# A change to a kernel

A Trainium2 kernel in Tile. Each change is traced through the code before it is run; then its result is given, and at the end why.

## The inputs

From the reference program:

~~~python
D_MODEL = 2048
BATCH = 1
SEQ = 512
DEPTH = 1
CTX_LEN = 256
GRID_W = 64
EPS = 1e-6
GLA_HEADS = 4
GLA_DK = 256
GLA_DV = 512
GLA_KEY = GLA_HEADS * GLA_DK
GLA_VAL = GLA_HEADS * GLA_DV
GLA_RANK = 16
GLA_GATE_NORM = 16.0
GLA_CHUNK = 64
RNN_WIDTH = D_MODEL
RNN_BLOCKS = 16
RNN_BLOCK_W = RNN_WIDTH // RNN_BLOCKS
CONV_W = 4
CONV_PAD = (2, 1)
LRU_C = 8.0
IN_SIZES = (GLA_KEY, GLA_KEY, GLA_VAL, GLA_VAL, GLA_RANK, GLA_RANK, RNN_WIDTH, RNN_WIDTH, D_MODEL, D_MODEL)
D_IN = sum(IN_SIZES)
kernel_name = "hybrid_gla_rglru_parallel_prefix_block"
_drawn_inputs = setup_inputs
def setup_inputs(seed: int = 0) -> dict:
    key = jax.random.key(seed)
    ks = jax.random.split(key, 24)
    f32 = jnp.float32
    nrm = lambda k, shape, fan_in: jax.random.normal(k, shape, f32) * fan_in ** -0.5
    x = jax.random.normal(ks[0], (BATCH, SEQ, D_MODEL), f32)
    c = jax.random.normal(ks[1], (BATCH, D_MODEL), f32)
    ctx = jax.random.normal(ks[2], (BATCH, CTX_LEN, D_MODEL), f32)
    c_ctx = jax.random.normal(ks[3], (D_MODEL,), f32)
    w_ada = nrm(ks[4], (DEPTH, D_MODEL, 3 * D_MODEL), D_MODEL) * 0.5
    b_ada = 0.02 * jax.random.normal(ks[5], (DEPTH, 3 * D_MODEL), f32)
    g_norm = 1.0 + 0.05 * jax.random.normal(ks[6], (DEPTH, D_MODEL), f32)
    w_in = nrm(ks[7], (DEPTH, D_MODEL, D_IN), D_MODEL)
    w_gla_a = nrm(ks[8], (DEPTH, 2, GLA_RANK, GLA_KEY), GLA_RANK)
    b_gla_a = 0.5 * jax.random.normal(ks[9], (DEPTH, 2, GLA_KEY), f32)
    g_gla_out = 1.0 + 0.05 * jax.random.normal(ks[10], (DEPTH, GLA_DV), f32)
    w_conv = nrm(ks[11], (DEPTH, CONV_W, RNN_WIDTH), CONV_W)
    b_conv = 0.02 * jax.random.normal(ks[12], (DEPTH, RNN_WIDTH), f32)
    w_rg_a = nrm(ks[13], (DEPTH, 2, RNN_BLOCKS, RNN_BLOCK_W, RNN_BLOCK_W), RNN_BLOCK_W)
    b_rg_a = 0.1 * jax.random.normal(ks[14], (DEPTH, 2, RNN_WIDTH), f32)
    w_rg_x = nrm(ks[15], (DEPTH, 2, RNN_BLOCKS, RNN_BLOCK_W, RNN_BLOCK_W), RNN_BLOCK_W)
    b_rg_x = 0.1 * jax.random.normal(ks[16], (DEPTH, 2, RNN_WIDTH), f32)
    u = jax.random.uniform(ks[17], (DEPTH, 2, RNN_WIDTH), f32, minval=0.9, maxval=0.999)
    a0 = u ** (1.0 / LRU_C)
    lam = jnp.log(a0) - jnp.log1p(-a0)
    w_o_gla = nrm(ks[18], (DEPTH, GLA_VAL, D_MODEL), GLA_VAL)
    w_o_rnn = nrm(ks[19], (DEPTH, RNN_WIDTH, D_MODEL), RNN_WIDTH)
    b_merge = 0.1 * jax.random.normal(ks[20], (DEPTH, 2 * D_MODEL), f32)
    w_out = nrm(ks[21], (DEPTH, D_MODEL, D_MODEL), D_MODEL)
    g_final = 1.0 + 0.05 * jax.random.normal(ks[22], (D_MODEL,), f32)
    return {"x": x, "c": c, "ctx": ctx, "c_ctx": c_ctx, "w_ada": w_ada, "b_ada": b_ada, "g_norm": g_norm,
            "w_in": w_in, "w_gla_a": w_gla_a, "b_gla_a": b_gla_a, "g_gla_out": g_gla_out, "w_conv": w_conv,
            "b_conv": b_conv, "w_rg_a": w_rg_a, "b_rg_a": b_rg_a, "w_rg_x": w_rg_x, "b_rg_x": b_rg_x, "lam": lam,
            "w_o_gla": w_o_gla, "w_o_rnn": w_o_rnn, "b_merge": b_merge, "w_out": w_out, "g_final": g_final}
def setup_inputs(seed=0):
    import zlib
    import numpy as np
    out = dict(_drawn_inputs(seed))
    spreads = {}
    factors = {'g_norm': 2.753,
     'g_gla_out': 8.0,
     'b_rg_a': 8.0,
     'b_rg_x': 6.343,
     'b_merge': 4.399,
     'b_conv': 2.809}
    for name, (base, spread) in spreads.items():
        noise = np.random.default_rng([zlib.crc32(name.encode()), seed]).standard_normal(out[name].shape)
        drawn = base * np.exp(spread * noise) if base else spread * noise
        out[name] = __import__('jax').numpy.asarray(drawn.astype(out[name].dtype))
    for name, factor in factors.items():
        out[name] = (out[name] * factor).astype(out[name].dtype)
    return out
~~~

## The kernel

This version passes the check below. Parts that the changes do not touch are left out, as marked.

~~~python
import concourse.bass as bass
import concourse.tile as tile
from concourse import mybir
from concourse.masks import make_identity
F32 = mybir.dt.float32
F32R = mybir.dt.float32r
AF = mybir.ActivationFunctionType
ALU = mybir.AluOpType
PSUM = bass.MemoryType.PSUM
DRAM = bass.MemoryType.DRAM
P = 128
D = 2048
KT = 16
TX = 512
TC = 256
TA = TX + TC
EPS = 1e-6
WAIT = "wait"
PC_C, PC_CC, PC_SH, PC_SC, PC_GN = 0, 16, 32, 48, 64
# ... lines 20 to 22 left out
W_K01 = 0
# ... lines 24 to 35 left out
class Piece:
    def __init__(self, src, mm=None, post=None, conv=None, pre=None, n=1024):
        self.src, self.mm, self.post, self.conv, self.pre, self.n = src, mm, post, conv, pre, n
        self.hi = self.lo = self.raw = self.raws = self.before = None
class Kern:
    def __init__(self, tc, a, out):
        self.tc, self.nc, self.a, self.out = tc, tc.nc, a, out
        self.side = []
        self.pend = ()
        self.T = {"pe": 0.0, "dve": 0.0, "act": 0.0}
        self.rdy = {}
# ... lines 47 to 56 left out
        self.T[eng] = t + cost
        self.rdy[out.name] = t + cost + 0.1
    TABLE = {AF.Sigmoid: "sig", AF.Exp: "exp", AF.Tanh: "exp", AF.Sqrt: "sqrt", AF.Ln: "ln"}
    def act(self, out, in_, func=AF.Copy, **kw):
        t = self.TABLE.get(func, self.table)
        sw = 1.3 if t != self.table else 0.0
        self.table = t
        self._op("act", self._n(in_) / 1200.0 + 0.2 + sw, out, in_)
        if "accum_out" in kw:
            self.rdy[kw["accum_out"].name] = self.T["act"] + 0.1
        return self.nc.scalar.activation(out=out, in_=in_, func=func, **kw)
    def tt(self, out, in0, in1, op):
        self._op("dve", self._n(out) / 960.0 + 0.08, out, in0, in1)
        return self.nc.vector.tensor_tensor(out=out, in0=in0, in1=in1, op=op)
    def ts(self, out, in0, s1, s2=None, op0=ALU.mult, op1=None):
        self._op("dve", self._n(out) / 960.0 + 0.08, out, in0, s1)
        if op1 is None:
            return self.nc.vector.tensor_scalar(out=out, in0=in0, scalar1=s1, scalar2=None, op0=op0)
        return self.nc.vector.tensor_scalar(out=out, in0=in0, scalar1=s1, scalar2=s2, op0=op0, op1=op1)
# ... lines 76 to 83 left out
    def side_load(self, out, in_):
        self.rdy[out.name] = self.T["pe"] + 5.0
        self.nc.sync.dma_start(out=out, in_=in_)
    def dep(self, *tiles):
        return tuple(t.name for t in tiles)
    def hilo(self, hi, lo, src):
        self.act(hi, src)
        self.tt(lo, src, hi.bitcast(F32), ALU.subtract)
# ... lines 92 to 95 left out
    def mm3(self, out, w, x, start, stop):
        (wh, wl), (xh, xl) = w, x
        self.mm(out, wh, xh, start, False)
        self.mm(out, wh, xl, False, False)
        self.mm(out, wl, xh, False, stop)
    def rstd(self, out, ss, n, tmp):
        v, y = tmp[:, 0], tmp[:, 1]
        self.ts(v, ss, 1.0 / n, EPS, ALU.mult, ALU.add)
        self.act(y, v, AF.Sqrt)
        self.nc.vector.reciprocal(out=y, in_=y)
        self.tt(out, y, y, ALU.mult)
        self.tt(out, out, v, ALU.mult)
        self.ts(out, out, -0.5, 1.5, ALU.mult, ALU.add)
        self.tt(out, out, y, ALU.mult)
    def load(self, p):
# ... lines 111 to 113 left out
        p.raw = raws[self.nraw % len(raws)].tile([P, 1024], F32, tag="raw", name="raw")
        self.nraw += 1
        self.nc.sync.dma_start(out=p.raw[:, 0:p.n], in_=p.src)
    def do_split(self, p):
        if p.conv:
            p.conv(p.raw)
        else:
            p.hi = self.ring.tile([P, 1024], F32R, tag="whi", name="whi")
            p.lo = self.ring.tile([P, 1024], F32R, tag="wlo", name="wlo")
            self.hilo(p.hi[:, 0:p.n], p.lo[:, 0:p.n], p.raw[:, 0:p.n])
    def run_side(self, force=False, lim=3.0):
        T = self.T
        while self.side:
            if not force:
                if max(T["dve"], T["act"]) - T["pe"] > lim:
                    return
                if any(self.rdy.get(n, 0.0) > T["pe"] for n in self.pend):
                    return
            try:
                r = next(self.side[0])
            except StopIteration:
                self.side.pop(0)
                self.pend = ()
                continue
            if r == WAIT:
                return
# ... lines 140 to 145 stand in the diff
            self.run_side(True)
    def flush_side(self):
        while self.side:
            self.run_side(True)
    def run(self, pieces):
        n = len(pieces)
        nl = ns = 0
        real = [i for i, p in enumerate(pieces) if p.mm]
        for j, i in enumerate(real):
            target = real[min(j + 2, len(real) - 1)] + 1
            if j + 2 >= len(real):
                target = n
            while ns < target:
                while nl < min(n, ns + 1):
# ... lines 160 to 163 left out
            while nl < n and nl - ns < len(pieces[nl].raws or self.raws):
# ... lines 165 to 169 left out
            for _ in p.mm(p.hi, p.lo) or ():
# ... lines 171 to 174 left out
    def g_feat(self, w0, evac, ctx, pre=None):
        st = {}
        ps = []
        def mk(pi):
            def mm(hi, lo):
                if pi == 0:
                    st["x"] = [self.px.tile([P, 512], F32, tag="px", name="px") for _ in range(2)]
                    if ctx:
                        st["c"] = self.pc.tile([P, 2, 256], F32, tag="pc", name="pc")
                h = hi.rearrange("p (k c) -> p k c", c=256)
                l = lo.rearrange("p (k c) -> p k c", c=256)
                for seg in ((0, 1) if ctx else (0,)):
                    for kk in range(4):
                        if kk or seg:
# ... lines 189 to 204 left out
    def g_tok(self, w0, evac):
        st = {}
        ps = []
        def mk(pi):
            def mm(hi, lo):
                if pi == 0:
                    st["x"] = [self.px.tile([P, 2, 256], F32, tag="px", name="px") for _ in range(2)]
                    st["c"] = self.pc.tile([P, 2, 256], F32, tag="pc", name="pc")
                h = hi.rearrange("p (k c) -> p k c", c=256)
                l = lo.rearrange("p (k c) -> p k c", c=256)
                for seg in range(3):
                    for kk in range(4):
                        if kk or seg:
                            yield
                        k = pi * 4 + kk
                        for j in range(2):
                            if seg < 2:
                                o, t0, xh, xl = st["x"][seg], (2 * seg + j) * P, self.xhi, self.xlo
                            else:
                                o, t0, xh, xl = st["c"], j * P, self.chi, self.clo
                            self.mm3(o[:, j, :], (xh[:, k, t0:t0 + P], xl[:, k, t0:t0 + P]),
                                     (h[:, kk, :], l[:, kk, :]), k == 0 and j == 0, k == KT - 1)
            return mm
        for pi in range(4):
            ps.append(Piece(self.a["w"][w0 + pi], mk(pi), (lambda: evac(st["c"], *st["x"])) if pi == 3 else None))
        return ps
    def build(self):
        tc, nc, a = self.tc, self.nc, self.a
        pools = {}
        def open_pool(name, **kw):
            cm = tc.tile_pool(name=name, **kw)
            pools[name] = cm
            return cm.__enter__()
        def close_pool(name):
            pools.pop(name).__exit__(None, None, None)
        self.open_pool, self.close_pool = open_pool, close_pool
        dram = open_pool("dram", bufs=1, space=DRAM)
        const = open_pool("const", bufs=1)
        raw = open_pool("raw", bufs=2)
        self.raws, self.nraw = [raw] * 2, 0
        self.ring = open_pool("ring", bufs=3)
        xp = open_pool("xp", bufs=1)
        self.px = open_pool("px", bufs=4, space=PSUM)
        self.pc = open_pool("pc", bufs=2, space=PSUM)
        self.ps = open_pool("ps", bufs=1, space=PSUM)
        self.kS = dram.tile([8, P, TA], F32, tag="kS", name="kS")
        self.vS = dram.tile([4, P, 6, 512], F32, tag="vS", name="vS")
        self.yS = dram.tile([8, P, 2, 512], F32, tag="yS", name="yS")
        self.oS = dram.tile([8, P, 2, 512], F32, tag="oS", name="oS")
        self.gS = dram.tile([32, P, 512], F32, tag="gS", name="gS")
# ... lines 255 to 269 stand in the diff
        cpool = open_pool("cx", bufs=1)
# ... lines 271 to 283 stand in the diff
                self.evac_k(0)(ct, kx[ct], kc[ct // 2][:, ct % 2, :])
        pcs = self.la_pieces()
        pcs[0].before = to_rnn
        main = []
        for j in range(8):
            main += self.g_feat(W_R + 4 * j, self.evac_r(j), True)
            main += self.g_feat(W_GR + 4 * j, self.evac_gr(j), False)
            if j < 7:
                main += self.g_tok(W_V + 4 * j, self.evac_v(j))
        for j in range(2):
            main += self.g_feat(W_K23 + 4 * j, self.evac_k(2 + j), True)
        main += self.g_tok(W_V + 28, self.evac_v(7))
        gp = self.gate_pieces()
        mixed = []
        for i, p in enumerate(main):
            mixed.append(p)
            if i >= 8 and gp:
                mixed.append(gp.pop(0))
        first += pcs + mixed + gp
        def to_gla():
            self.flush_side()
            close_pool("rnn")
            close_pool("cx")
            self.st = open_pool("st", bufs=3)
            self.gl = open_pool("gla", bufs=1)
            self.side.append(self.gla_all())
        main = []
        pg = [self.g_feat(W_M8 + 4 * j, self.evac_m(2 * j), False) for j in range(16)]
# ... lines 312 to 319 stand in the diff
        def swap():
            self.flush_side()
            close_pool("gla")
            self.yp = yp = open_pool("yp", bufs=1)
            self.m1 = yp.tile([P, KT, 512], F32, tag="m1", name="m1")
            R["y"] = [yp.tile([P, KT, 512], F32R, tag=t, name=t) for t in ("yhi", "ylo")]
        def swap_x():
            R["o"] = [xp.tile([P, KT, 512], F32R, tag=t, name=n) for t, n in (("xhi", "ohi"), ("xlo", "olo"))]
        def swap_m():
            self.mhi, self.mlo = [self.yp.tile([P, KT, 512], F32R, tag=t, name=n)
                                  for t, n in (("yhi", "mhi"), ("ylo", "mlo"))]
        def conv(r, i):
            def f(raw):
                hi, lo = R[r]
                self.hilo(hi[:, 2 * i:2 * i + 2, :].rearrange("p a t -> p (a t)"),
                          lo[:, 2 * i:2 * i + 2, :].rearrange("p a t -> p (a t)"), raw)
# ... lines 336 to 338 left out
        cy = [Piece(flat(self.yS, i), conv=conv("y", i), pre=swap if i == 0 else None) for i in range(8)]
        co = [Piece(flat(self.oS, i), conv=conv("o", i), pre=swap_x if i == 0 else None) for i in range(8)]
        n = len(main) - 8
        for i in range(8):
            main.insert(n + 2 * i + 1, cy[i])
        for j in range(8):
            g = self.g_out(W_OR + 4 * j, R, "y", self.evac_or(j))
            if j == 0:
                main += g
            else:
                main += [x for i in range(4) for x in ([g[i], co.pop(0)] if co else [g[i]])]
        for j in range(8):
            g = self.g_out(W_OG + 4 * j, R, "o", self.evac_og(j))
            if j == 0:
                p0 = g[0].mm
                g[0].mm = lambda hi, lo: (swap_m(), p0(hi, lo))[1]
            main += g
        self.xp = xp
        for j in range(4):
            main += self.g_final(j)
        self.run(first + main)
        self.flush_side()
        for n in list(pools)[::-1]:
            close_pool(n)
# ... lines 363 to 383 stand in the diff
        lam = par[:, PC_LAM:PC_LAM + 32]
        e, z, z2, w = (sp.tile([P, 32], F32, name=f"cp{i}") for i in range(4))
        self.act(e, lam, AF.Abs)
        self.act(e, e, AF.Exp, scale=-1.0)
        self.ts(z, e, 2.0, None, ALU.add)
        nc.vector.reciprocal(out=z, in_=z)
        self.tt(z, z, e, ALU.mult)
        self.tt(z2, z, z, ALU.mult)
        nc.vector.memset(w, 1.0 / 17)
        for m in (15, 13, 11, 9, 7, 5, 3, 1):
            self.tt(w, w, z2, ALU.mult)
            self.ts(w, w, 1.0 / m, None, ALU.add)
        self.tt(w, w, z, ALU.mult)
        self.ts(z, lam, -1.0, 0.0, ALU.mult, ALU.max)
        self.stt(w, w, 2.0, z, ALU.mult, ALU.add)
        self.ts(self.cp, w, -8.0)
        ss = sp.tile([P, 6], F32, name="ss")
# ... lines 401 to 410 stand in the diff
            if i == 0:
                self.pa = self.ps.tile([4, 512], F32, tag="sa", name="pa")
            for kk in range(2):
                k = 2 * i + kk
                for j, w_ in enumerate((hi, lo)):
                    self.mm(self.pa, S[:, k, :], w_[:, kk * 512:(kk + 1) * 512], k == 0 and j == 0, k == KT - 1 and j == 1)
            if i == 7:
# ... lines 418 to 431 stand in the diff
            for i in range(n):
                nc.tensor.transpose(pt[:, i * P:(i + 1) * P], tok[4 * s + i][:, k * P:(k + 1) * P], self.ident)
            m, b = AB[:, k, 0, s:s + 1], AB[:, k, 1, s:s + 1]
            hf = sp.tile([P, 512], F32, tag="hf", name="hf", bufs=2)
            nn = n * P
# ... lines 437 to 483 stand in the diff
        for pi in range(2):
            def mm(hi, lo, pi=pi):
                if pi == 0:
                    st["x"] = self.px.tile([96, 512], F32, tag="px", name="px")
                    st["c"] = self.pc.tile([96, 256], F32, tag="pc", name="pc")
                h = hi[:, 0:768].rearrange("p (k c) -> p k c", c=96)
                l = lo[:, 0:768].rearrange("p (k c) -> p k c", c=96)
                for kk in range(8):
                    k = pi * 8 + kk
                    w = (h[:, kk, :], l[:, kk, :])
                    self.mm3(st["x"], w, (self.xhi[:, k, :], self.xlo[:, k, :]), k == 0, k == KT - 1)
                    self.mm3(st["c"], w, (self.chi[:, k, :], self.clo[:, k, :]), k == 0, k == KT - 1)
                    yield
            def post():
                for dst, src in ((self.lax[:, 0:TC], st["c"]), (self.lax[:, TC:TA], st["x"])):
                    self.act(dst, src)
                    self.tt(dst[64:96], src[64:96], dst[64:96].bitcast(F32), ALU.subtract)
            ps.append(Piece(self.a["wla"][pi], mm, post if pi == 1 else None, n=768))
        return ps
    def evac_k(self, h):
        def f(ct, x, c):
            kt = self.rp.tile([P, TA], F32, tag="stg", name="kt", bufs=2)
            self.act(kt[:, 0:TC], c, AF.Copy, scale=0.0625)
            self.act(kt[:, TC:TA], x, AF.Copy, scale=0.0625)
            self.nc.gpsimd.dma_start(out=self.kS[2 * h + ct], in_=kt)
        return f
    def evac_v(self, j):
        def f(c, x0, x1):
            h, o = j // 2, (j % 2) * 256
            for i, t in enumerate((c, x0, x1)):
                s = self.rp.tile([P, 2, 256], F32, tag="stg", name="vt", bufs=2)
                self.act(s, t)
                self.nc.gpsimd.dma_start(out=self.vS[h, :, 2 * i:2 * i + 2, o:o + 256], in_=s)
        return f
    def evac_r(self, j):
        def f(ct, x, c):
            self.need(lambda: self.conv_done >= 2 * j + ct - 2)
            xr = self.rp.tile([P, TA], F32, tag="xr", name="xr", bufs=3)
            self.act(xr[:, 0:TC], c)
            self.act(xr[:, TC:TA], x)
            self.xr[2 * j + ct] = xr
# ... lines 525 to 528 left out
        def f(ct, x, c):
            self.need(lambda: self.gr_done >= 2 * j + ct - 2)
            g = self.rp.tile([P, TX], F32, tag="gr", name="gr", bufs=3)
            self.act(g, x)
            self.gr[2 * j + ct] = g
            self.side.append(self.rnn_block(2 * j + ct))
        return f
    def rnn_block(self, b):
        nc, rp, par = self.nc, self.rp, self.par
# ... lines 538 to 561 left out
            pcx = self.ps.tile([P, 256], F32, tag="sb", name="rc")
# ... lines 563 to 608 left out
    def gate_pieces(self):
        out = []
        for hf in range(2):
            for k in range(KT):
                def conv(raw, hf=hf, k=k):
# ... lines 614 to 622 left out
    def gate_row(self, acc, hf):
        nc = self.nc
        for j in range(2):
            row = self.rp.tile([1, 512], F32, tag="grow", name="grow")
# ... lines 627 to 630 left out
            c0 = hf * 1024 + j * 512
# ... lines 632 to 635 left out
        def f(ct, x, c):
            if ct == 0:
                self.need(lambda: self.q_done >= h)
                self.qn = self.gl.tile([P, 2, TX], F32, tag="q", name="q")
            self.act(self.qn[:, ct, :], x)
            if ct == 1:
                self.qt[h] = self.qn
# ... lines 643 to 645 left out
        def f(ct, x, c):
            if j == 0 and ct == 0:
                self.need(lambda: self.heads_done >= h)
                self.sg[h] = self.gl.tile([P, 4, TX], F32, tag="sgg", name="sgg")
            e = 2 * j + ct
            s = self.sg[h][:, e, :]
            self.act(s, x, AF.Sigmoid)
            self.stt(s, x, self.par[:, PC_GO + e:PC_GO + e + 1], s, ALU.mult, ALU.mult)
        return f
    def evac_m(self, t):
        def f(ct, x, c):
            s = self.st.tile([P, 512], F32, tag="st", name="mst")
            self.act(s, x, AF.Sigmoid, bias=self.par[:, PC_BM + t + ct:PC_BM + t + ct + 1])
            self.nc.gpsimd.dma_start(out=self.gS[t + ct], in_=s)
# ... lines 660 to 668 left out
    def gla_z(self, h):
        nc, gl, par = self.nc, self.gl, self.par
# ... lines 671 to 678 left out
            pzc = self.ps.tile([P, 256], F32, tag="sb", name="pzc")
# ... lines 680 to 685 left out
    def gla_log(self, h):
        gl, Z = self.gl, self.Z
        Zf = Z.rearrange("p a t -> p (a t)")
        T = [gl.tile([P, 1024], F32, tag="s", name="lt", bufs=3) for _ in range(3)]
# ... lines 690 to 718 left out
    def gla_scores(self, h):
# ... lines 720 to 724 left out
        pcs = [self.pc.tile([P, 512], F32, tag="pc", name="pcs") for _ in range(2)]
        s_t = lambda: gl.tile([P, 2, TX], F32, tag="s", name="st", bufs=3)
        h_t = lambda: gl.tile([P, 2, TX], F32R, tag="h", name="ht", bufs=7)
        b4 = lambda t: t.rearrange("p a (c t) -> p a c t", t=P)
        cpv = lambda o, i: nc.vector.tensor_copy(out=o, in_=i)
        S = {}
        def views(d):
            cz = Z[:, 2 * d:2 * d + 2, :]
            return b4(cz), cz[:, :, TC:TA], (P - 1 if d == 0 else 0)
        def make_ctx(d):
            c4, cx, last = views(d)
            Bt = c4[:, :, :, last]
            eB = self.sm.tile([P, 2, 6], F32, tag="eB", name="eB")
            self.act(eB, Bt, AF.Exp, scale=0.0625)
            q1 = s_t()
# ... lines 740 to 746 left out
            if d == 0:
# ... lines 748 to 753 left out
                self.tt(bl[:, :, 0], Bt[:, :, 0], Bt[:, :, 1], ALU.add)
                cpv(bl[:, :, 1], Bt[:, :, 1])
            else:
                cpv(pre[:, :, 2:3], X(3))
                self.tt(pre[:, :, 1:2], X(3), X(2), ALU.mult)
                self.tt(pre[:, :, 0:1], pre[:, :, 1:2], X(1), ALU.mult)
                cpv(fa[:, :, 1:2], X(2))
                self.tt(fa[:, :, 0:1], X(1), X(2), ALU.mult)
                cpv(fb[:, :, 0:1], X(1))
                self.tt(bl[:, :, 1], Bt[:, :, 0], Bt[:, :, 1], ALU.add)
                cpv(bl[:, :, 0], Bt[:, :, 0])
            self.T["dve"] += 1.0
            yield 0
            kc = s_t()[:, :, 0:TC]
            self.tt(b4(kc), bl.unsqueeze(3).to_broadcast([P, 2, 2, P]), c4[:, :, 0:2, :], ALU.subtract)
# ... lines 769 to 780 stand in the diff
            q1, fa, fb = S["q1"]
            qa = s_t()
            o, i = (1, 3) if d == 0 else (0, 0)
# ... lines 784 to 797 stand in the diff
            for s in range(2):
                for dt in range(2):
                    w = (kch[:, dt, s * P:(s + 1) * P], kch[:, dt, TC + s * P:TC + (s + 1) * P])
                    self.mm3(pcs[s], w, (q3h[:, dt, :], q3l[:, dt, :]), d == 0 and dt == 0, d == 1 and dt == 1)
        def make_k(d):
            c4, cx, last = views(d)
            k1 = s_t()
            self.tt(b4(k1), c4[:, :, 2:6, last:last + 1].to_broadcast([P, 2, 4, P]), b4(cx), ALU.subtract)
            self.act(k1, k1, AF.Exp, scale=0.0625)
# ... lines 807 to 813 stand in the diff
            G = s_t()
# ... lines 815 to 827 stand in the diff
            qah, qal, qb = S["q"]
            pa = self.ps.tile([P, 512], F32, tag="sa", name="pa_")
            pb = self.ps.tile([P, 512], F32, tag="sb", name="pb_")
            ka, kb, kl = (0, 1, 2) if d == 0 else (3, 2, 1)
            kw = lambda dt, j: (k1h[:, dt, j * P:(j + 1) * P], k1l[:, dt, j * P:(j + 1) * P])
            for dt in range(2):
                self.mm3(pa[:, 0:384], kw(dt, ka), (qah[:, dt, 0:384], qal[:, dt, 0:384]), dt == 0, dt == 1)
            for dt in range(2):
                self.mm3(pb[:, 0:256], kw(dt, kb), (qb[:, dt, 0:256], qb[:, dt, 256:512]), dt == 0, dt == 1)
            for dt in range(2):
                self.mm3(pb[:, 256:512], kw(dt, kl), (qah[:, dt, 256:512], qal[:, dt, 256:512]), False, dt == 1)
            if d == 0:
                dst = ((2, 128, 512, pa[:, 0:384]), (3, 256, 512, pb[:, 0:256]), (4, 384, 512, pb[:, 384:512]))
            else:
                dst = ((5, 0, 384, pa[:, 0:384]), (4, 0, 256, pb[:, 0:256]), (3, 0, 128, pb[:, 384:512]))
            for j, t0, t1, src in dst:
# ... lines 844 to 850 stand in the diff
        def mm_diag(d):
            qdh, qdl, _ = S["qd"]
            kdh, kdl = S["kd"]
            pd = [self.ps.tile([P, 2, 256], F32, tag=t, name="pd") for t in ("sa", "sb")]
            for j in range(4):
                w0 = min(j, 2) * P
                for dt in range(2):
                    self.mm3(pd[j // 2][:, j % 2, :], (kdh[:, dt, j * P:(j + 1) * P], kdl[:, dt, j * P:(j + 1) * P]),
                             (qdh[:, dt, w0:w0 + 256], qdl[:, dt, w0:w0 + 256]), dt == 0 and j % 2 == 0, dt == 1)
            m = gl.tile([P, 4, P], F32, tag="dg", name="dg") if d == 0 else \
                s_t().rearrange("p a t -> p (a t)")[:, 0:512].rearrange("p (j t) -> p j t", t=P)
# ... lines 862 to 867 left out
            S["m", d] = m
        for d in range(2):
            yield from make_ctx(d)
            yield 0
            if d == 1:
                yield self.dep(*S["kd"])
                mm_diag(0)
                yield 0
                if h < 3:
                    yield from self.gla_up(h + 1)
            yield from make_q(d)
# ... lines 879 to 916 stand in the diff
        v = self.v
        log = self.gla_log(h + 1) if h < 3 else iter(())
        po = [self.pc.tile([P, 512], F32, tag="pc", name="po"), self.pc.tile([P, 512], F32, tag="pc", name="po"),
              self.ps.tile([P, 512], F32, tag="sa", name="po"), self.ps.tile([P, 512], F32, tag="sb", name="po")]
        ss = self.sm.tile([P, 4], F32, tag="oss", name="oss")
        rs = self.sm.tile([P, 4], F32, tag="ors", name="ors")
        tmp = self.sm.tile([P, 2, 4], F32, tag="otmp", name="otmp")
        for t in range(4):
            yield self.dep(Ah, Al, *v[2])
# ... lines 926 to 945 stand in the diff
            yield 0
        for i in range(2):
            nc.gpsimd.dma_start(out=self.oS[2 * h + i].rearrange("p a t -> p (a t)"),
                                in_=sgg[:, 2 * i:2 * i + 2, :].rearrange("p a t -> p (a t)"))
        self.heads_done = h + 1
        yield from log
    def g_out(self, w0, R, r, evac):
        st = {}
        ps = []
        for pi in range(4):
            def mm(hi, lo, pi=pi):
                if pi == 0:
                    st["x"] = [self.px.tile([P, 512], F32, tag="px", name="px") for _ in range(2)]
                act = R[r]
                h = hi.rearrange("p (k c) -> p k c", c=256)
                l = lo.rearrange("p (k c) -> p k c", c=256)
                for kk in range(4):
                    if kk:
                        yield
                    k = pi * 4 + kk
                    for ct in range(2):
                        self.mm3(st["x"][ct], (h[:, kk, ct * P:(ct + 1) * P], l[:, kk, ct * P:(ct + 1) * P]),
                                 (act[0][:, k, :], act[1][:, k, :]), k == 0, k == KT - 1)
            def post():
                for ct in range(2):
                    evac(ct, st["x"][ct])
            ps.append(Piece(self.a["w"][w0 + pi], mm, post if pi == 3 else None))
        return ps
    def evac_or(self, j):
        def f(ct, x):
            t = 2 * j + ct
            s = self.st.tile([P, 512], F32, tag="st", name="gst")
            self.nc.gpsimd.dma_start(out=s, in_=self.gS[16 + t])
            self.tt(self.m1[:, t, :], x, s, ALU.mult)
        return f
    def evac_og(self, j):
        def f(ct, x):
            t = 2 * j + ct
            s = self.st.tile([P, 512], F32, tag="st", name="gst")
            self.nc.gpsimd.dma_start(out=s, in_=self.gS[t])
            self.tt(s, x, s, ALU.mult)
            m = self.m1[:, t, :]
            self.tt(m, m, s, ALU.add)
            self.hilo(self.mhi[:, t, :], self.mlo[:, t, :], m)
        return f
    def g_final(self, j):
        nc, a = self.nc, self.a
        st = {}
        ps = []
        def setup():
            self.xres = self.xp.tile([P, 4, D], F32, tag="xhi", name="xres")
            gv = self.xp.tile([P, 4, D], F32, tag="xlo", name="gv")
# ... lines 998 to 1012 left out
        def evac(t):
            c0 = j * 512
            xr = self.xres[:, t, c0:c0 + 512]
            y = self.st.tile([P, 512], F32, tag="st", name="yt")
# ... lines 1017 to 1020 left out
        held = []
        for pi in range(8):
            def mm(hi, lo, pi=pi):
                if pi == 0:
                    if j == 0:
                        setup()
                    if j % 2 == 0:
                        st["o"] = [self.px.tile([P, 512], F32, tag="px", name="px") for _ in range(4)]
                    else:
                        st["o"] = [self.pc.tile([P, 512], F32, tag="pc", name="px") for _ in range(2)] + \
                                  [self.ps.tile([P, 512], F32, tag=t, name="px") for t in ("sa", "sb")]
# ... lines 1032 to 1048 left out
    def finish(self, t):
        nc = self.nc
        s = self.sm.tile([P, 2], F32, tag="fs2", name="fs2")
        ss = self.sm.tile([P, 1], F32, tag="fss2", name="fss2")
        rs = self.sm.tile([P, 1], F32, tag="frs", name="frs")
        tmp = self.sm.tile([P, 2, 1], F32, tag="ftmp", name="ftmp")
        self.tt(s, self.fss[:, t, 0:2], self.fss[:, t, 2:4], ALU.add)
        self.tt(ss, s[:, 0:1], s[:, 1:2], ALU.add)
        self.rstd(rs, ss, D, tmp)
        for c0, c1 in ((0, 1280), (1280, D)):
            v = self.xres[:, t, c0:c1]
            if c0 == 0:
                self.ts(v, v, rs)
            else:
                self.act(v, v, AF.Copy, scale=rs)
            nc.sync.dma_start(out=self.out[t * P:(t + 1) * P, c0:c1], in_=v)
def pack(i):
# ... lines 1066 to 1080 left out
    ada = f("w_ada")[0]
    ss = np.stack([ada[:, 2048:4096].reshape(D, 8, 256), ada[:, 0:2048].reshape(D, 8, 256)], axis=2).reshape(D, 4096)
# ... lines 1083 to 1096 left out
    par = np.concatenate([
# ... lines 1098 to 1102 left out
    pair = np.array([[1, 0], [1, 0], [0, 1], [0, 1]], np.float32)
# ... lines 1104 to 1122 left out
~~~

## The check

Each version is built for the chip and then run in the instruction-level simulator with its race detector on. The run must end, and the outputs must be finite and agree with the reference within bounds. A version can fail by a data race, a semaphore race, a deadlock, NaN or inf, wrong values, a read of memory that it has not written, or a refusal by the build. The simulator fills memory that was never written with NaN and refuses most reads of bytes that still belong to an earlier tile. Tile gives a tile its slot at its first write; tiles of one tag take their slots in the order in which the code first writes them, while other ready work may be reordered; a deadlock over slots is found when the kernel is built.

## Change 1, to the kernel above

~~~diff
--- before.py
+++ after.py
@@ -140,6 +140,15 @@
             self.pend = r or ()
             if force:
                 return
+    @staticmethod
+    def zipg(*gens):
+        gens = list(gens)
+        while gens:
+            for g in list(gens):
+                try:
+                    yield next(g)
+                except StopIteration:
+                    gens.remove(g)
     def need(self, done):
         while not done():
             assert self.side
@@ -255,15 +264,11 @@
         self.rS = dram.tile([1, D], F32, tag="rS", name="rS")
         self.par = const.tile([P, NPAR], F32, name="par")
         self.ident = const.tile([P, P], F32, name="ident")
-        self.mask = const.tile([P, 384], F32, name="mask")
         self.ones = const.tile([P, 1], F32, name="ones")
         self.cp = const.tile([P, 32], F32, name="cp")
-        self.lax = const.tile([96, TA], F32R, name="lax")
         self.sm = open_pool("sm", bufs=2)
         nc.sync.dma_start(out=self.par, in_=a["par"])
         make_identity(nc, self.ident)
-        nc.gpsimd.memset(self.mask, 1.0)
-        nc.gpsimd.memset(self.mask.rearrange("p (b t) -> p b t", t=P)[:, :, 0:1], 0.0)
         nc.gpsimd.memset(self.ones, 1.0)
         self.xhi = xp.tile([P, KT, TX], F32R, tag="xhi", name="xhi")
         self.xlo = xp.tile([P, KT, TX], F32R, tag="xlo", name="xlo")
@@ -271,13 +276,19 @@
         self.chi = cpool.tile([P, KT, TC], F32R, tag="chi", name="chi")
         self.clo = cpool.tile([P, KT, TC], F32R, tag="clo", name="clo")
         sp = open_pool("start", bufs=1)
-        kx, kc, first = self.start(sp)
+        kx, kc, first, finish = self.start(sp)
         more = [open_pool("raw0", bufs=3)] * 3 + [raw] * 2
         for p in first[:-6]:
             p.raws = more
         def to_rnn():
+            finish()
             close_pool("raw0")
             close_pool("start")
+            late = open_pool("late", bufs=1, side="right")
+            self.mask = late.tile([P, 384], F32, name="mask")
+            self.lax = late.tile([96, TA], F32R, name="lax")
+            nc.gpsimd.memset(self.mask, 1.0)
+            nc.gpsimd.memset(self.mask.rearrange("p (b t) -> p b t", t=P)[:, :, 0:1], 0.0)
             self.rp = open_pool("rnn", bufs=1)
             self.gacc = self.rp.tile([P, 1024], F32, tag="gacc", name="gacc")
             for ct in range(4):
@@ -312,8 +323,10 @@
         for h, n in enumerate((3, 3, 2, 8)):
             main += self.g_feat(W_Q + 4 * h, self.evac_q(h), False)
             for j in range(2):
+                main += pg.pop(0)
+            for j in range(2):
                 main += self.g_feat(W_G + 4 * (2 * h + j), self.evac_g(h, j), False)
-            for j in range(n):
+            for j in range(n - 2):
                 main += pg.pop(0)
         main[0].before = to_gla
         R = {}
@@ -363,21 +376,19 @@
     def start(self, sp):
         nc, a = self.nc, self.a
         par = self.par
-        tok = [sp.tile([P, D], F32, name=f"tok{i}") for i in range(6)]
-        for i in range(6):
-            src = a["x"][i * P:(i + 1) * P, :] if i < 4 else a["ctx"][(i - 4) * P:(i - 3) * P, :]
-            nc.scalar.dma_start(out=tok[i], in_=src)
         sg = sp.tile([P, 2, 16], F32, name="sg")
         self.cs = self.sm.tile([P, 2, 16], F32, name="cs", bufs=1)
         S = sp.tile([P, KT, 4], F32R, name="S")
         cin = par[:, PC_C:PC_C + 32].rearrange("p (s k) -> p s k", s=2)
         self.act(sg, cin, AF.Sigmoid)
+        tok = [sp.tile([P, D], F32, name=f"tok{i}") for i in range(6)]
+        for i in range(6):
+            src = a["x"][i * P:(i + 1) * P, :] if i < 4 else a["ctx"][(i - 4) * P:(i - 3) * P, :]
+            nc.scalar.dma_start(out=tok[i], in_=src)
         self.tt(self.cs, sg, cin, ALU.mult)
         for s in range(2):
             self.act(S[:, :, 2 * s], self.cs[:, s, :])
             self.tt(S[:, :, 2 * s + 1], self.cs[:, s, :], S[:, :, 2 * s].bitcast(F32), ALU.subtract)
-        pair = sp.tile([4, 2], F32, name="pair")
-        nc.sync.dma_start(out=pair, in_=a["pair"])
         sc1 = sp.tile([P, 16], F32, name="sc1")
         self.ts(sc1, par[:, PC_SC:PC_SC + 16], 1.0, None, ALU.add)
         AB = sp.tile([P, KT, 2, 2], F32, name="AB")
@@ -401,10 +412,10 @@
         rs = sp.tile([P, 6], F32, name="rs")
         tmp = sp.tile([P, 2, 6], F32, name="rtmp")
         junk = self.xlo[:, 0:4, :].rearrange("p k t -> p (k t)")
-        def scale_rows():
-            self.rstd(rs, ss, D, tmp)
-            for i in range(6):
-                self.ts(tok[i], tok[i], rs[:, i:i + 1])
+        def norm(i):
+            self.act(junk, tok[i], AF.Square, accum_out=ss[:, i:i + 1])
+            self.rstd(rs[:, i:i + 1], ss[:, i:i + 1], D, tmp[:, :, i:i + 1])
+            self.ts(tok[i], tok[i], rs[:, i:i + 1])
         kx = [None] * 4
         kc = [None] * 2
         def ada(i, hi, lo):
@@ -418,14 +429,17 @@
                 self.row = sp.tile([4, 512], F32, tag="row", name="row")
                 self.act(self.row, self.pa)
         def mod(b):
-            pm = self.ps.tile([P, 4, 2], F32, tag="sb", name="pm")
+            pm = self.ps.tile([P, 4, 4], F32, tag="sb", name="pm")
             for j in range(4):
-                nc.tensor.matmul(pm[:, j, :], lhsT=self.row[:, j * P:(j + 1) * P], rhs=pair, start=True, stop=True,
-                                 skip_group_check=True)
+                nc.tensor.transpose(pm[:, j, :], self.row[:, j * P:(j + 1) * P], self.ident[0:4, 0:4])
+            ms = sp.tile([P, 4, 4], F32, tag="ms", name="ms")
+            m2 = sp.tile([P, 4, 2], F32, tag="m2", name="m2")
+            self.act(ms, pm)
+            self.tt(m2, ms[:, :, 0::2], ms[:, :, 1::2], ALU.add)
             for kk in range(2):
                 k = 2 * b + kk
-                self.ts(AB[:, k, 0, :], pm[:, kk, :], sc1[:, k:k + 1], par[:, PC_GN + k:PC_GN + k + 1], ALU.add, ALU.mult)
-                self.ts(AB[:, k, 1, :], pm[:, 2 + kk, :], par[:, PC_SH + k:PC_SH + k + 1], None, ALU.add)
+                self.ts(AB[:, k, 0, :], m2[:, kk, :], sc1[:, k:k + 1], par[:, PC_GN + k:PC_GN + k + 1], ALU.add, ALU.mult)
+                self.ts(AB[:, k, 1, :], m2[:, 2 + kk, :], par[:, PC_SH + k:PC_SH + k + 1], None, ALU.add)
         def trans(k, s):
             n, hi, lo = ((4, self.xhi, self.xlo), (2, self.chi, self.clo))[s]
             pt = self.ps.tile([P, 512], F32, tag="sb", name="pt")
@@ -437,47 +451,57 @@
             self.act(hi[:, k, :], pt[:, 0:nn], AF.Identity, scale=m, bias=b)
             self.ts(hf[:, 0:nn], pt[:, 0:nn], m, b, ALU.mult, ALU.add)
             self.tt(lo[:, k, :], hf[:, 0:nn], hi[:, k, :].bitcast(F32), ALU.subtract)
-        def k01(b, hi, lo):
-            if b == 0:
+        kw = {}
+        def k01_split(b):
+            def f(raw):
+                kw[b] = [sp.tile([P, 1024], F32R, tag=t, name=t) for t in ("khi", "klo")]
+                self.hilo(*kw[b], raw)
+            return f
+        def k01(b, part):
+            if b == 0 and part == 0:
                 for i in range(4):
                     kx[i] = self.px.tile([P, 512], F32, tag="px", name="px")
                 for i in range(2):
                     kc[i] = self.pc.tile([P, 2, 256], F32, tag="pc", name="pc")
-            for kk in range(2):
-                k = 2 * b + kk
-                for ct in range(4):
-                    c0 = kk * 512 + ct * P
-                    w_ = (hi[:, c0:c0 + P], lo[:, c0:c0 + P])
-                    self.mm3(kx[ct], w_, (self.xhi[:, k, :], self.xlo[:, k, :]), k == 0, k == KT - 1)
-                    self.mm3(kc[ct // 2][:, ct % 2, :], w_, (self.chi[:, k, :], self.clo[:, k, :]),
-                             k == 0 and ct % 2 == 0, k == KT - 1)
-        def step(b, i):
-            if b < 0:
-                return
-            if i == 0:
-                mod(b)
-            elif i < 5:
-                trans(2 * b + (i - 1) // 2, (i - 1) % 2)
+            hi, lo = kw[b]
+            kk, ct = part // 4, part % 4
+            k = 2 * b + kk
+            c0 = kk * 512 + ct * P
+            w_ = (hi[:, c0:c0 + P], lo[:, c0:c0 + P])
+            self.mm3(kx[ct], w_, (self.xhi[:, k, :], self.xlo[:, k, :]), k == 0, k == KT - 1)
+            self.mm3(kc[ct // 2][:, ct % 2, :], w_, (self.chi[:, k, :], self.clo[:, k, :]),
+                     k == 0 and ct % 2 == 0, k == KT - 1)
+        def step(b, i, f):
+            if b > 1 and i < 4:
+                k01(b - 2, 4 + i)
+            f()
+            if b > 0:
+                if i == 0:
+                    mod(b - 1)
+                elif i < 5:
+                    trans(2 * (b - 1) + (i - 1) // 2, (i - 1) % 2)
+                for part in ((), (), (), (), (), (0,), (1,), (2, 3))[i]:
+                    k01(b - 1, part)
         pcs = []
         for b in range(8):
             for i in range(8):
                 def mm(hi, lo, b=b, i=i):
-                    ada(i, hi, lo)
-                    step(b - 1, i)
-                    if b == 0:
-                        if i >= 2:
-                            self.act(junk, tok[i - 2], AF.Square, accum_out=ss[:, i - 2:i - 1])
-                        if i == 7:
-                            scale_rows()
+                    step(b, i, lambda: ada(i, hi, lo))
+                    if b == 0 and i > 1:
+                        norm(i - 2)
+                if i == 6 and b > 0:
+                    pcs.append(Piece(a["w"][W_K01 + b - 1], conv=k01_split(b - 1)))
                 pcs.append(Piece(a["wss"][b * 8 + i], mm))
-                if i == 5 and b > 0:
-                    pcs.append(Piece(a["w"][W_K01 + b - 1], lambda hi, lo, b=b - 1: k01(b, hi, lo)))
-        def last(hi, lo):
-            for i in range(5):
-                step(7, i)
-            k01(7, hi, lo)
-        pcs.append(Piece(a["w"][W_K01 + 7], last))
-        return kx, kc, pcs
+        last = []
+        pcs.append(Piece(a["w"][W_K01 + 7], conv=last.append))
+        def finish():
+            for i in range(8):
+                step(8, i, lambda: None)
+                if i == 3:
+                    k01_split(7)(last[0])
+            for i in range(4):
+                k01(7, 4 + i)
+        return kx, kc, pcs, finish
     def la_pieces(self):
         st = {}
         ps = []
@@ -769,12 +793,15 @@
             self.act(kc, kc, AF.Exp, scale=0.0625)
             q3 = s_t()
             self.tt(b4(q3), b4(q1), pre.unsqueeze(3).to_broadcast([P, 2, 4, P]), ALU.mult)
+            yield 0
             q3h, q3l = h_t(), h_t()
+            self.act(q3h, q3)
             self.tt(kc, kc, k[:, :, 0:TC], ALU.mult)
-            self.hilo(q3h, q3l, q3)
             yield 0
             kch = h_t()
-            self.hilo(kch[:, :, 0:TC], kch[:, :, TC:2 * TC], kc)
+            self.act(kch[:, :, 0:TC], kc)
+            self.tt(q3l, q3, q3h.bitcast(F32), ALU.subtract)
+            self.tt(kch[:, :, TC:2 * TC], kc, kch[:, :, 0:TC].bitcast(F32), ALU.subtract)
             S["ctx"] = q3h, q3l, kch
             S["q1"] = q1, fa, fb
         def make_q(d):
@@ -784,14 +811,16 @@
             self.tt(b4(qa)[:, :, 0:3, :], b4(q1)[:, :, o:o + 3, :],
                     fa[:, :, 0:3].unsqueeze(3).to_broadcast([P, 2, 3, P]), ALU.mult)
             nc.gpsimd.tensor_copy(out=qa[:, :, 384:512], in_=b4(q1)[:, :, i, :])
+            yield 0
             qbf = s_t()[:, :, 0:256]
             lo_b = 2 if d == 0 else 0
             self.tt(b4(qbf), b4(q1)[:, :, lo_b:lo_b + 2, :], fb.unsqueeze(3).to_broadcast([P, 2, 2, P]), ALU.mult)
-            qb = h_t()
-            self.hilo(qb[:, :, 0:256], qb[:, :, 256:512], qbf)
-            yield 0
-            qah, qal = h_t(), h_t()
-            self.hilo(qah, qal, qa)
+            qb, qah, qal = h_t(), h_t(), h_t()
+            self.act(qah, qa)
+            yield 0
+            self.act(qb[:, :, 0:256], qbf)
+            self.tt(qal, qa, qah.bitcast(F32), ALU.subtract)
+            self.tt(qb[:, :, 256:512], qbf, qb[:, :, 0:256].bitcast(F32), ALU.subtract)
             S["q"] = qah, qal, qb
         def mm_ctx(d):
             q3h, q3l, kch = S["ctx"]
@@ -807,7 +836,9 @@
             yield 0
             self.tt(k1, k1, k[:, :, TC:TA], ALU.mult)
             k1h, k1l = h_t(), h_t()
-            self.hilo(k1h, k1l, k1)
+            self.act(k1h, k1)
+            yield 0
+            self.tt(k1l, k1, k1h.bitcast(F32), ALU.subtract)
             S["k"] = k1h, k1l
         def make_qd(d):
             c4, cx, last = views(d)
@@ -815,13 +846,17 @@
             self.tt(b4(G), b4(cx), b4(cx)[:, :, :, 63:64].to_broadcast([P, 2, 4, P]), ALU.subtract)
             qd = s_t()
             self.act(qd, G, AF.Exp, scale=0.0625)
+            yield 0
             self.act(G, G, AF.Exp, scale=-0.0625)
-            yield 0
             self.tt(qd, qd, q, ALU.mult)
             if d == 1:
                 self.q_done = h + 1
+            yield 0
             qdh, qdl = h_t(), h_t()
-            self.hilo(qdh, qdl, qd)
+            self.act(qdh, qd)
+            self.tt(G, G, k[:, :, TC:TA], ALU.mult)
+            yield 0
+            self.tt(qdl, qd, qdh.bitcast(F32), ALU.subtract)
             S["qd"] = qdh, qdl, G
         def mm_blk(d):
             k1h, k1l = S["k"]
@@ -844,7 +879,6 @@
                 self.hilo(Ah[:, j, t0:t1], Al[:, j, t0:t1], src)
         def make_kd(d):
             G = S["qd"][2]
-            self.tt(G, G, k[:, :, TC:TA], ALU.mult)
             kdh, kdl = h_t(), h_t()
             self.hilo(kdh, kdl, G)
             S["kd"] = kdh, kdl
@@ -879,38 +913,45 @@
             yield self.dep(*S["ctx"])
             mm_ctx(d)
             yield 0
-            yield from make_k(d)
-            yield 0
-            yield from make_qd(d)
+            yield from self.zipg(make_k(d), make_qd(d))
             yield self.dep(*S["k"], *S["q"])
             mm_blk(d)
             yield 0
             make_kd(d)
             yield 0
+        v = []
+        vr = []
+        def load_v(i):
+            vr.append(s_t())
+            self.side_load(vr[i], self.vS[h, :, 2 * i:2 * i + 2, :])
+        load_v(0)
+        load_v(1)
         if h < 3:
             yield from self.gla_z(h + 1)
-        v = []
         def conv_v(i):
-            vr = s_t()
-            self.side_load(vr, self.vS[h, :, 2 * i:2 * i + 2, :])
-            yield self.dep(vr)
+            yield self.dep(vr[i])
             a_, b_ = h_t(), h_t()
-            self.hilo(a_, b_, vr)
+            self.hilo(a_, b_, vr[i])
             v.append((a_, b_))
         yield self.dep(*S["kd"])
         mm_diag(1)
         yield 0
         for s in range(2):
             self.hilo(Ah[:, s, :], Al[:, s, :], pcs[s])
+            yield 0
+        yield from conv_v(0)
+        load_v(2)
         yield 0
-        for i in range(3):
-            yield from conv_v(i)
-            yield 0
+        yield from conv_v(1)
+        yield 0
         m = S["m", 1]
         self.tt(m, m, S["m", 0], ALU.add)
         for j in range(4):
             self.hilo(Ah[:, 2 + j, j * P:(j + 1) * P], Al[:, 2 + j, j * P:(j + 1) * P], m[:, j, :])
+            yield 0
+        yield from conv_v(2)
         self.v = v
+        self.junk2 = S["m", 0].rearrange("p a t -> p (a t)")
     def gla_out(self, h):
         nc = self.nc
         Ah, Al = self.A
@@ -926,20 +967,26 @@
             for s in range(6):
                 self.mm3(po[t], (Ah[:, s, t * P:(t + 1) * P], Al[:, s, t * P:(t + 1) * P]),
                          (v[s // 2][0][:, s % 2, :], v[s // 2][1][:, s % 2, :]), s == 0, s == 5)
-            j = self.st.tile([P, 512], F32, tag="st", name="oj")
-            self.act(j, po[t], AF.Square, accum_out=ss[:, t:t + 1])
+            self.act(self.junk2, po[t], AF.Square, accum_out=ss[:, t:t + 1])
             next(log, None)
             yield 0
         self.rstd(rs, ss, 512, tmp)
         sgg = self.sg[h]
+        on = {}
+        def norm(t):
+            on[t] = self.st.tile([P, 512], F32, tag="st", name="on")
+            self.ts(on[t], po[t], rs[:, t:t + 1])
+        norm(0)
+        yield 0
         for t in range(4):
-            on = self.st.tile([P, 512], F32, tag="st", name="on")
-            self.ts(on, po[t], rs[:, t:t + 1])
+            if t < 3:
+                norm(t + 1)
             next(log, None)
-            yield self.dep(on)
+            yield self.dep(on[t])
             pt = (self.pc if t < 2 else self.ps).tile([P, 4, P], F32, tag=("pc", "pc", "sa", "sb")[t], name="pt")
             for e in range(4):
-                nc.tensor.transpose(pt[:, e, :], on[:, e * P:(e + 1) * P], self.ident)
+                self.rdy[pt.name] = self.T["pe"] = self.T["pe"] + 0.11
+                nc.tensor.transpose(pt[:, e, :], on[t][:, e * P:(e + 1) * P], self.ident)
             w = sgg[:, :, t * P:(t + 1) * P]
             self.tt(w, pt, w, ALU.mult)
             next(log, None)
~~~

### Trace

1. Hunks in order.
   - `zipg`: alternates generators.
   - `build`: mask and lax leave `const` for a right-side pool `late`; `finish()` heads `to_rnn`.
   - `main`: two m groups move between Q and G.
   - `start`: `sg` is computed before the tok loads; `pair` is dropped.
   - `norm(i)` replaces `scale_rows`.
   - `mod`: four transposes into `pm` [P,4,4] (tag sb), then `ms`, `m2`.
   - `k01`: conv pieces, new tags khi/klo, eight parts per block, and a deferred last block.
   - `make_ctx`, `make_q`, `make_k`, `make_qd`: hi and lo halves separated; `G*k` moves out of `make_kd`.
   - Scores tail: `load_v` prefetch on tag s; `junk2` aliases the dg tile.
   - `gla_out`: `on` is produced one step ahead on tag st.

2. `mod`. The rows of `pa` follow `S[:, k, 2s]` (hi) and `2s+1` (lo). The removed `pair` summed rows 0+1 and 2+3. `ms[:, :, 0::2]` plus `ms[:, :, 1::2]` gives the same sums at [j, s]. Each transpose takes [4,128] with a [4,4] identity and fills columns 4j..4j+3, so all 16 columns are written before `self.act(ms, pm)`. Does the next transpose destroy earlier columns? The Trainium skill's PSUM page says a first write clears bits, not data, and nothing accumulates here. The values agree.

3. `row` has one slot. It is written in `ada(·,7)` of block b-1 and read by `mod(b-1)` in step (b,0); its next write is at (b,7). `ada(b,0)` takes the `sa` slot after the copy to `row`. The order holds.

4. Is `kw[b-1]` written before part 0 uses it at (b,5)? The conv piece lies between (b,5) and (b,6), so by list order it comes too late. But `run` splits up to `real[j+2] + 1`, and conv pieces are absent from `real`. At mm (b,4) the target is (b,6)+1, which includes the conv, so `kw[b-1]` exists before (b,4).

5. Does that split overwrite khi while block b-2 still needs it? Parts 4..7 of b-2 run at (b,0)..(b,3). At (b,3) the target is (b,5)+1, which stops just short of the conv. Thus the new khi is first written after the last read in the code. Middle trip b=4: `kw[2]` ends at (4,3) and `kw[3]` begins before mm (4,4).

6. Parts: (b,5) does 0, (b,6) does 1, (b,7) does 2 and 3, and 4..7 come in the next block: all eight. Trans for k=2(b-1) and 2(b-1)+1 runs at i=1..4, before part 0. Start flags: at k=0, ct 0 and 2 start the banks of kc[0] and kc[1]; ct 1 and 3 find clear bits and overwrite. The accumulation is right.

7. Tail. `finish` runs `step(8, i, ...)`: k01(6,4..7) at i=0..3, mod(7), trans of 14 and 15, `k01_split(7)(last[0])` after k01(6,7), then parts 0..3 at i=5..7 and 4..7 in the closing loop. k=15 receives its stop. `to_rnn` calls `finish()` before closing `start` and before `evac_k` reads kx.

8. `last.append` keeps a raw tile alive while `run` counts its piece as split. Is its slot taken? The piece is among the last six of 72, so it is in `raw`, not `raw0`. `raw` has two slots: while this tile waits, la0 and la1 go through the other slot or wait. No load that `finish` depends on has to wait for this tile's slot, so no cycle forms. Where `before` is called is left out; the old `to_rnn` already had to follow the final start mm.

9. `norm(i)` runs at (0,2)..(0,7) for toks 0..5, each with its own column of ss, rs and tmp. The first trans is at (1,1), after all six. `junk` in xlo is later overwritten by trans, a tracked hazard.

10. Space in the start phase: raw 8192, ring 24576, xp 65536, cx 32768, tok 49152, khi/klo 8192, row 2048, hf 4096, raw0 12288; sum 206848 of about 212,800 bytes. The remaining 6,000 or so hold ident 512, cp 128, ones, roughly 1.5 KiB of small start tiles, par and sm. NPAR and part of sm are left out, so the total cannot be formed. Moving mask and lax recovers 4608 bytes here.

11. `late` is written by memset (mask) in `to_rnn` and by the la post (lax) after it; both are read in the gla phase. Being on the right side, it does not obstruct closing `rnn` and `cx`.

12. Tag s, three slots. `make_q`: q1, qa, qbf. `zipg`: k1, G, qd; q1, qa and qbf have had their last reads. Tail: vr0, vr1 and m of d=1 make three; vr2 comes after conv_v(0) has read vr0. gla_log's three T tiles follow conv_v(2). Whether gla_z takes an s tile is left out; one slot stays free then.

13. Tag h, seven slots. make_ctx(1): qd and kd of d=0 (4) plus q3h, q3l, kch = 7. mm_diag(0) frees four; make_q adds three to ctx for 6. mm_ctx frees three; k and qd add four to q's three = 7. mm_blk frees five before kd takes two. v takes six after mm_diag(1). No eighth tile is asked for.

14. `zipg` data: `act(qd, G)` precedes the in-place `act(G, G)`, and `G*k` precedes `make_kd`. `q_done` is set after the q read is issued. k1l is written before `S["k"]` is used, since zipg exhausts both generators.

15. `junk2`: the dg tile's last data read is `self.tt(m, m, S["m", 0], ALU.add)`, before gla_out's squares. The next dg tile is in mm_diag(0) of h+1, whose log this gla_out is still driving.

16. `on`: at most two live, `on[t]` and `on[t+1]`, out of three st slots; mst tiles can use the third and free it by DMA. pt 0 takes a pc slot once norm(0) has read po[0]; pt 1 follows norm(1), pt 2 norm(2), pt 3 norm(3), all issued earlier.

17. Main groups: 2+(n-2)=n for 3, 3, 2, 8, totalling 16. `main[0]` is still Q's first piece, so st is open before evac_m.

18. No fault was found. The riskiest new access is the single khi/klo slot, closed by `target = real[min(j + 2, len(real) - 1)] + 1` with the conv placed before (b,6). The residual risk is the space total and the unprinted lines. The forecast is a pass.

Verdict before the run: it passes the check (chance of passing: 83 in 100).

### Result

The version passed the check.

## Why change 1 passed

A near version deadlocked:

~~~text
DeadlockException: Deadlock detected!
Tile khi_1539 (needed by I-1541, InstActivation from kernel.py::67) is waiting for a slot of tag 'khi' (without tag= or offset=, a tile's tag is its name) of pool 'start' (bufs=1); all of that tag's slots are held by khi_1500.
Tile raw_1547 (needed by I-1548, InstDMACopy from kernel.py::116) is waiting for a slot of tag 'raw' (without tag= or offset=, a tile's tag is its name) of pool 'raw' (bufs=2); all of that tag's slots are held by raw_1510, raw_1527.
If the tiles on a line above must be live at the same time, raise bufs= for their tag or give some of them another tag.
  line 1164, in kernel: build(nc, {n: v.shape for n, v in arrays.items()})
[cut]
~~~

From that version to this one:

~~~diff
--- before.py
+++ after.py
@@ -493,8 +493,11 @@
                     pcs.append(Piece(a["w"][W_K01 + b - 1], conv=k01_split(b - 1)))
                 pcs.append(Piece(a["wss"][b * 8 + i], mm))
-        pcs.append(Piece(a["w"][W_K01 + 7], conv=k01_split(7)))
+        last = []
+        pcs.append(Piece(a["w"][W_K01 + 7], conv=last.append))
         def finish():
             for i in range(8):
                 step(8, i, lambda: None)
+                if i == 3:
+                    k01_split(7)(last[0])
             for i in range(4):
                 k01(7, 4 + i)
~~~

The pass hinges on the one slot of tag khi (pool `start`, `bufs=1`) in the last start block. `run` splits every piece up to `real[min(j + 2, len(real) - 1)] + 1`. For b up to 7 the conv piece lies between (b,5) and (b,6), so it is split just before mm (b,4), after the last parts of the previous block at (b,0) to (b,3).

The piece for block 7 breaks that spacing. It follows (7,7), so it is split before mm (7,6), two real pieces after block 6's split, while `k01(6, ...)` still has parts 1 to 3 in (7,6) and (7,7) and parts 4 to 7 in `finish`.

With `conv=k01_split(7)` that is the message's pair: khi_1539 waits for khi_1500, the tile of block 6. The blocked activation likely also keeps a raw slot (raw_1510 or raw_1527), so raw_1547 cannot load. The message as printed does not show why the remaining reads of khi_1500 could not be issued, so that edge of the cycle stays open.

In the passing version `conv=last.append` only stores the raw tile. `k01_split(7)(last[0])` runs at `i == 3`, after `k01(b - 2, 4 + i)` has issued part 7 of block 6. The message shows the tag's one slot (`bufs=1`) still held by khi_1500; Tile releases a slot only after all accesses to its tile.

On a chip. No chip run of this version is shown, and a pass in the simulator leaves that open.

The trace in hindsight. The forecast was right. Step 7 decided it: it places the split of block 7 after `k01(6,7)`, the order that the near version lacks. Step 5 holds for b up to 7, that is for `kw[0]` to `kw[6]`, and its middle trip is correct. Step 18 credits only the `target` line; for the tail the protection is the `i == 3` call. The start-phase sum, 206848 of about 212,800 bytes, recounts correctly, as do the h count of 7 and the 72 pieces. The result settles the space doubt of step 10 for the build, and the raw-slot doubt of step 8. Steps 8, 10 and 12 rested partly on left-out lines: where `before` is called, NPAR and `sm`, and `gla_z`.

To carry over. When a tile with one slot is filled by a look-ahead loop, check the last block separately: its fill may be issued before the previous tile's remaining reads, which the spacing of the earlier blocks had kept ahead of it.
